# A change to a kernel

A Trainium2 kernel in raw Bass. Each change is traced through the code before it is run; then its result is given, and at the end why.

## The inputs

From the reference program:

~~~python
D_MODEL = 1024
BATCH = 1
SEQ = 512
DEPTH = 1
ATTN_WIDTH = 512
N_HEADS = 8
HEAD_DIM = 64
N_KV_GROUPS = 2
HEADS_PER_GROUP = N_HEADS // N_KV_GROUPS
KV_WIDTH = N_KV_GROUPS * HEAD_DIM
CMP_LEN = 32
CMP_STRIDE = 16
CMP_HIDDEN = 256
SEL_BLOCK = 64
SEL_TOPN = 16
WINDOW = 512
Q_BLOCK = 64
N_BRANCH = 3
ROPE_THETA = 10000.0
SSM_WIDTH = D_MODEL - ATTN_WIDTH
SSM_GROUP = 16
SSM_GROUPS = SSM_WIDTH // SSM_GROUP
SSM_STATE = 64
SSM_CHUNK = 128
DT_MIN = 1e-3
DT_MAX = 1e-1
EPS = 1e-6
IN_WIDTH = ATTN_WIDTH + 6 * KV_WIDTH + ATTN_WIDTH + N_BRANCH * N_HEADS + 2 * SSM_WIDTH
DEPTH_2 = 2
GRID_W = 64
NA_HEADS = 8
NA_HEAD_DIM = 64
NA_WIDTH = NA_HEADS * NA_HEAD_DIM
NA_WIN_R = 8
NA_WIN_C = 16
DA_HEADS = 4
DA_HEAD_DIM = 64
DA_V_DIM = 2 * DA_HEAD_DIM
DA_WIDTH = DA_HEADS * DA_V_DIM
MIX_WIDTH = NA_WIDTH + DA_WIDTH
IN_COLS = 4 * NA_WIDTH + 4 * DA_WIDTH
Q_BLOCK_2 = 128
T5_BUCKETS = 32
T5_MAX_EXACT = 8
T5_MAX_DIST = 128
NORM_EPS = 1e-6
SUBLN_EPS = 1e-5
def setup_inputs(seed=0):
    out = dict(first_inputs(seed))
    for name, value in second_inputs(seed + 1).items():
        if name != "x":
            out[name + "_2"] = value
    return out
def setup_inputs(seed=0):
    import zlib
    import numpy as np
    out = dict(_drawn_inputs(seed))
    spreads = {}
    factors = {'b_ada': 8.0,
     'norm_g': 8.0,
     'q_norm_g': 8.0,
     'k_cmp_norm_g': 8.0,
     'k_slc_norm_g': 8.0,
     'k_win_norm_g': 8.0,
     'cmp_pos_k': 8.0,
     'cmp_pos_v': 5.947,
     'cmp_w1_k': 3.843,
     'cmp_w2_k': 3.819,
     'ssm_a_re': 64.0,
     'ssm_a_im': 51.968,
     'ssm_log_dt': 64.0,
     'ssm_b_re': 64.0,
     'ssm_b_im': 64.0,
     'ssm_c_re': 64.0,
     'ssm_c_im': 60.88,
     'glu_b': 8.0,
     'norm_g_2': 6.3,
     'na_rpb_2': 7.061,
     'lambda_q2_2': 3.301,
     'subln_g_2': 8.0,
     'final_g_2': 28.415}
    for name, (base, spread) in spreads.items():
        noise = np.random.default_rng([zlib.crc32(name.encode()), seed]).standard_normal(out[name].shape)
        drawn = base * np.exp(spread * noise) if base else spread * noise
        out[name] = __import__('jax').numpy.asarray(drawn.astype(out[name].dtype))
    for name, factor in factors.items():
        out[name] = (out[name] * factor).astype(out[name].dtype)
    return out
~~~

## The kernel

This version passes the check below. Parts that the changes do not touch are left out, as marked.

~~~python
import math
from contextlib import ExitStack
import numpy as np
import concourse.bass as bass
from concourse import mybir
T = 512
D = 1024
P = 128
NT = T // P
KD = D // P
AW = 512
NH, HD, NG = 8, 64, 2
CL, CS, NCMP = 32, 16, 32
SG, SC, SN = 32, 16, 64
GP = SG // 2
LC = 8
NCH = T // LC
NAH, DAH, DAV = 8, 4, 128
GRID, GROWS = 64, 8
KCOL = [0, 8, 24, 32]
KW = 32 * GROWS
LAYERS = 2
SLOT = KD * 512
SLOTS = 2
ARENA = 24368
HC = 256
NEG = -1.0e30
EPS, SUB_EPS = 1e-6, 1e-5
SCALE = HD ** -0.5
GELU_A, GELU_B = math.sqrt(2.0 / math.pi), 0.044715
COLS = {}
ROWS = {}
CONS = {}
def _lay(table, names):
    at = 0
    for name, n in names:
        table[name] = (at, at + n)
        at += n
    return at
N_COLS = _lay(COLS, [("a_re", GP), ("a_im", GP), ("log_dt", GP), ("c", KD), ("norm_g", KD), ("b_ada", 2 * KD),
# ... lines 41 to 43 left out
N_ROWS = _lay(ROWS, [("q_g", HD), ("kc_g", HD), ("ks_g", HD), ("kw_g", HD), ("sub_g", LAYERS * DAV),
                     ("lq1", LAYERS * HD), ("lk1", LAYERS * HD), ("lq2", LAYERS * HD), ("lk2", LAYERS * HD)])
N_CONS = _lay(CONS, [("ident", P), ("causal", T), ("cmask", NT * NCMP), ("cos", NT * 32), ("sin", NT * 32),
                     ("chunk", NCH), ("power", LC + 1)])
def build(nc, io):
    fp32 = mybir.dt.float32
    fp32r = mybir.dt.float32r
    ALU = mybir.AluOpType
    ACT = mybir.ActivationFunctionType
    AX = mybir.AxisListType
    ADD, SUB, MUL, MAX, MIN = ALU.add, ALU.subtract, ALU.mult, ALU.max, ALU.min
    ctx = ExitStack()
    with ctx:
        def sb(name, n, parts=P):
            return ctx.enter_context(nc.sbuf_tensor(name, [parts, n], fp32))
        def sb2(name, n, dtype=fp32):
            return second.enter_context(nc.sbuf_tensor(name, [P, n], dtype))
        def sem(name):
            return ctx.enter_context(nc.semaphore(name))
        def cut(view, **dims):
            return view.rearrange("p (" + " ".join(dims) + ") -> p " + " ".join(dims), **dims)
# ... lines 65 to 73 left out
        with ExitStack() as first:
            sb1 = lambda name, n: first.enter_context(nc.sbuf_tensor(name, [P, n], fp32))
# ... lines 76 to 97 left out
        bank = [ctx.enter_context(nc.psum_tensor(f"bank{i}", [P, 512], fp32)) for i in range(8)]
        u_dram = nc.dram_tensor("u_dram", (AW, LC, NCH), fp32, kind="Internal").ap()
        y_dram = nc.dram_tensor("y_dram", (AW, LC, NCH), fp32, kind="Internal").ap()
        def col(name):
            return cols[:, COLS[name][0]:COLS[name][1]]
        def row(name):
            return rows[:, ROWS[name][0]:ROWS[name][1]]
        def con(name):
            return cons[:, CONS[name][0]:CONS[name][1]]
        x = cut(x_t[:, :], i=NT, f=D)
        hT = cut(hT_t[:, :], k=KD, t=T)
# ... lines 109 to 112 left out
        ident = con("ident")
        at = [0]
        def take(n):
            at[0] += n
            return arena[:, at[0] - n:at[0]]
# ... lines 118 to 135 left out
        mix = cut(cl[:, 0:2048], i=NT, f=AW)
        za = cut(cl[:, 2048:4096], i=NT, f=AW)
# ... lines 138 to 147 left out
        mod_row = soft[0:1, 0:2 * D]
# ... lines 149 to 160 left out
        def stat(n):
            sm_at[0] += n
            assert sm_at[0] <= 640
            return small[:, sm_at[0] - n:sm_at[0]]
# ... lines 165 to 185 left out
        hid, hid_t = pw[:, 0:256], pw[:, 256:512]
        spent = cols[:, COLS["b_re"][0]:COLS["c_im"][1]]
        vdup = cut(spent[:, 0:512], k=2, g=NG, m=P)
        vblk = cut(spent[:, 512:1024], g=NG, f=256)
        S = {n: sem(n) for n in (
# ... lines 191 to 202 left out
        def wide(w, c0, n):
            return w[:, c0:c0 + n].rearrange("(k p) n -> p k n", p=P)
# ... lines 205 to 217 left out
        chunks += [[((KD, 512, 0, 512), wide(io["w_out"], 512 * c, 512))] for c in range(2)]
        def slot(c, k, n):
            o = (c % SLOTS) * SLOT
            return cut(ring[:, o:o + k * n], k=k, n=n)
        def landed(c):
            return 16 * sum(len(chunks[j]) for j in range(c % SLOTS, c + 1, SLOTS))
        CH_U, CH_K, CH_W1, CH_Q, CH_KW, CH_ZS, CH_ZA, CH_GATE, CH_GLU, CH_WO = 4, 5, 6, 8, 9, 10, 11, 12, 14, 15
        UNITS1 = [(i, b, h) for i in range(NT) for b in range(2) for h in range(NH)]
        UNITS_NA = [(i, h) for h in range(NAH) for i in range(NT)]
        UNITS_DA = [(i, h) for h in range(DAH) for i in range(NT)]
        U_DA = [len(UNITS1) + l * (len(UNITS_NA) + len(UNITS_DA)) for l in range(LAYERS)]
        U_NA = [u + len(UNITS_DA) for u in U_DA]
        ST_DA = [len(UNITS1) + l * (len(UNITS_NA) + 2 * len(UNITS_DA)) for l in range(LAYERS)]
        ST_NA = [s + 2 * len(UNITS_DA) for s in ST_DA]
        def unit_of(step):
            if step < len(UNITS1):
                return step
            for l in range(LAYERS):
                if step < ST_NA[l]:
                    return U_DA[l] + (step - ST_DA[l]) // 2
                if step < ST_NA[l] + len(UNITS_NA):
                    return U_NA[l] + step - ST_NA[l]
        PT_U, PT_KC, PT_KV, PT_Q, PT_KW, PT_ZS, PT_ZA, PT_B2 = 0, 4, 6, 10, 14, 18, 22, 26
        HCS = 20
        KINDS = ("v", "g", "q", "k")
        KIND_COL = {"q": 0, "k": 1, "v": 2, "g": 3}
        def half_chunk(n):
            l, j = divmod(n, HCS)
            if j >= 16:
                return wide(w2out[l], (j - 16) * HC, HC)
            c0 = 2048 * (j < 8) + 512 * KIND_COL[KINDS[j // 2 % 4]]
            return wide(w2in[l], c0 + (j % 2) * HC, HC)
        def pt2(l, j):
            return PT_B2 + 32 * l + 2 * j
        FIRST = [(0, 0), (1, 0), (0, 1), (1, 1)] + [(j, a) for j in range(2, 8) for a in range(2)]
        SECOND = [(j, a) for j in range(8, 16) for a in range(2)]
        OUTS = [(16, 0), (16, 1), (17, 0), (17, 1), (18, 0), (19, 0), (18, 1), (19, 1)]
        def half_used(n):
            l, j = divmod(n, HCS)
            if j >= 16:
                return S["wo_done"], 8 * (l + 1) + OUTS.index((j, 1)) + 1
            return S["proj_done"], pt2(l, 0) + (FIRST + SECOND).index((j, 1)) + 1
        LOADS = NAH + DAH
        def bias_load(l, half, h):
            return LOADS * l + (h if half else DAH + h)
        def bias_read(n):
            l, h = divmod(n, LOADS)
            return ST_DA[l] + 2 * NT * (h + 1) if h < DAH else ST_NA[l] + NT * (h - DAH + 1)
        LAG, LAG_O = 3, 5
        S_BANKS = [6, 7, 0, 1]
        EARLY = 2
        MIX_AT = 2 * KD + 2
        ROW_BANKS = [(4, 5), (0, 1), (4, 5), (6, 7)]
        def mix_bank(m):
            return bank[4 + m] if m < 4 else bank[4 + m % 2]
        def prob_of(k):
            return prob[:, k % 4, :] if k < len(UNITS1) else prob2[:, k % 8, :]
        def probT_of(u):
            return probT[:, u % 2, :] if u < len(UNITS1) else probT2[:, u % 4, :]
        block = ctx.enter_context(nc.Block())
        @block.sync
        def _(sp):
# ... lines 280 to 282 left out
            for c, parts in enumerate(chunks):
                if c >= SLOTS:
                    sp.wait_ge(S["w_free"], c - SLOTS + 1)
                for (k, n, a, b), src in parts:
                    sp.dma_start(slot(c, k, n)[:, :, a:b], src).then_inc(arrive[c % SLOTS], 16)
            for n in range(HCS * LAYERS):
                if n >= 2:
# ... lines 290 to 299 left out
        def _(pool):
            steps = [0]
            def settle(ins):
                ins.then_inc(S["pool_step"], 1)
                steps[0] += 1
                pool.wait_ge(S["pool_step"], steps[0])
            def inv_root(n, mean, eps, done, parts=P, at_=0):
                sl = (slice(0, parts), slice(at_, at_ + n))
                settle(pool.tensor_scalar(ss[sl], ss[sl], 1.0 / mean, eps, MUL, ADD))
                pool.tensor_tensor(rstd[sl], ss[sl], mhalf[sl], ALU.pow).then_inc(S[done], 1)
# ... lines 310 to 317 left out
            settle(pool.tensor_copy(x2[:, 0, 0, T:T + 2 * CS:2], col("pos_k")))
            pool.tensor_copy(x2[:, 1, 0, T:T + 2 * CS:2], col("pos_v")).then_inc(S["x2_zero"], 1)
            pool.wait_ge(S["proj_evac"], PT_U + 4)
            pool.dma_start(u_dram.rearrange("(f p) s n -> p f (s n)", p=P), cut(uT, f=4, t=T)).then_inc(S["u_out"], 16)
            pool.wait_ge(S["u_out"], 16)
# ... lines 323 to 346 left out
            def load_bias(n):
                l, h = divmod(n, LOADS)
                if n >= 2:
                    pool.wait_ge(S["scores_taken"], bias_read(n - 2))
                src = io["t5_bias"][h] if h < DAH else io["na_bias"][l, h - DAH]
                pool.dma_start(bias_ring[:, n % 2, 0:src.shape[-1]], src).then_inc(bias_in[n % 2], 16)
            def x_rstd(r, parts):
                sums = cut(ssq, c=4, i=NT)
                for a in range(2):
                    pair = slice(2 * a, 2 * a + 2)
                    pool.wait_ge(S["n_stats"], 2 * r + a + 1)
                    if parts == 4:
                        settle(pool.tensor_tensor(sums[:, 0:2, pair], sums[:, 0:2, pair], sums[:, 2:4, pair], ADD))
                    settle(pool.tensor_tensor(ss[:, pair], sums[:, 0, pair], sums[:, 1, pair], ADD))
                    inv_root(2, D, EPS, "n_rstd", at_=2 * a)
# ... lines 362 to 377 left out
        def _(act):
            steps = [0]
            def settle(ins):
                ins.then_inc(S["act_step"], 1)
                steps[0] += 1
                act.wait_ge(S["act_step"], steps[0])
# ... lines 384 to 409 left out
            for c in range(4):
                act.wait_ge(S["ada_done"], c + 1)
                act.activation(mod_row[:, c * 512:(c + 1) * 512], bank[c][0:1, :], ACT.Copy).then_inc(S["mod_row"], 1)
            act.wait_ge(S["mod_ready"], 1)
            act.wait_ge(S["xT_evac"], 2 * NT)
# ... lines 415 to 417 left out
            def proj(p):
                act.wait_ge(S["proj_done"], p + 1)
                return bank[p % 4]
            for f in range(4):
                src = proj(PT_U + f)[:, :].rearrange("p (n s) -> p s n", s=LC)
                act.activation(cut(uT[:, f * T:(f + 1) * T], s=LC, n=NCH), src, ACT.Copy).then_inc(S["proj_evac"], 1)
            act.wait_ge(S["x2_zero"], 1)
            for s in range(2):
                src = proj(PT_KC + s)
                for g in range(NG):
                    act.activation(x2[0:HD, s, g, 0:T], src[g * HD:(g + 1) * HD, :], ACT.Copy)
                    ins = act.activation(x2[HD:P, s, g, 0:T - 1], src[g * HD:(g + 1) * HD, 1:T], ACT.Copy)
                ins.then_inc(S["proj_evac"], 1)
            for i in range(NT):
                src = proj(PT_KV + i)
                act.activation(kvs[:, i, :], src[:, 0:256], ACT.Copy).then_inc(S["proj_evac"], 1)
            act.wait_ge(S["cl_ready"], 1)
            for n in range(8):
# ... lines 436 to 446 left out
            for i in range(NT):
                src = proj(PT_Q + i)
                if i == 0:
                    act.wait_ge(S["u_out"], 16)
                act.activation(q_tok[:, i, :], src[:, :], ACT.Copy).then_inc(S["proj_evac"], 1)
            act.wait_ge(S["hid_ready"], 1)
            act.activation(hid_t, hid_t, ACT.Tanh, scale=GELU_A).then_inc(S["hid_tanh"], 1)
            for i in range(NT):
                src = proj(PT_KW + i)
                act.activation(kvw[:, i, :], src[:, 0:280], ACT.Copy).then_inc(S["proj_evac"], 1)
            act.wait_ge(S["kc_T"], 1)
            for u in range(2):
# ... lines 459 to 461 left out
            for n in range(4):
# ... lines 463 to 465 left out
                act.activation(dst, cut(bank[4 + n][:, :], a=8, n=NCH), ACT.Copy).then_inc(S["y_evac"], 1)
            act.wait_ge(S["proj_evac"], PT_KW + 4)
            act.activation(cut(gates, i=NT, f=24), kvw[:, :, 256:280], ACT.Tanh, scale=0.5).then_inc(S["gate_tanh"], 1)
            def move_zs(f):
                src = proj(PT_ZS + f)[:, :].rearrange("p (n s) -> p s n", s=LC)
                act.activation(cut(zsT[:, f, :], s=LC, n=NCH), src, ACT.Copy, scale=0.5)
                act.activation(cut(zth[:, f, :], s=LC, n=NCH), src, ACT.Tanh, scale=0.5).then_inc(S["proj_evac"], 1)
            def move_za(i):
                src = proj(PT_ZA + i)
                act.activation(za[:, i, :], src[:, :], ACT.Copy, scale=0.5)
                act.activation(prob[:, i, :], src[:, :], ACT.Tanh, scale=0.5).then_inc(S["proj_evac"], 1)
            def move_q(i):
                act.wait_ge(S["q_T"], i + 1)
                tok = slice(i * P, (i + 1) * P)
                act.activation(qTn[:, :, tok], cut(bank[4][:, :], h=4, t=P), ACT.Copy)
                act.activation(qTr[:, :, tok], cut(bank[5][:, :], h=4, t=P), ACT.Copy)
                act.activation(ksT[:, :, tok], cut(bank[6][:, 0:256], g=NG, t=P), ACT.Copy)
                act.activation(kwT[:, :, tok], cut(bank[6][:, 256:512], g=NG, t=P), ACT.Copy).then_inc(S["q_evac"], 1)
            for i in range(NT):
                for f in (2 * i % 4, 2 * i % 4 + 1):
# ... lines 486 to 494 left out
            for c in range(2):
                act.activation(gate_b[:, c * 512:(c + 1) * 512], bank[6 + c][:, :], ACT.Copy).then_inc(S["gate_ready"], 1)
            for n in range(2):
                act.wait_ge(S["cp_T"], n + 1)
                act.activation(probT[:, n, :], bank[2 + n][:, :], ACT.Copy).then_inc(S["cp_evac"], 1)
            for f in range(4):
                act.wait_ge(S["glu_done"], f + 1)
                act.activation(cut(uT, f=4, t=T)[:, f, :], bank[4 + f][:, :], ACT.Tanh, scale=0.5,
                               bias=glu_hb[:, f:f + 1]).then_inc(S["glu_tanh"], 1)
            def exp_step(k, width):
                act.wait_ge(S["scores_taken"], k + 1)
                p = prob_of(k)[:, 0:width]
                act.activation(p, p, ACT.Exp, scale=-1.0, bias=negm[:, k % 8:k % 8 + 1], accum_out=ssum[:, k % 8:k % 8 + 1])\
                    .then_inc(S["exp_done"], 1)
            def move_T(u, width):
                act.wait_ge(S["pT_done"], u + 1)
                deep = 2 if u < len(UNITS1) else 4
                if u >= deep:
                    act.wait_ge(S["o_done"], u - deep + 1)
                act.activation(probT_of(u)[:, 0:width], bank[2 + u % 2][:, 0:width], ACT.Copy).then_inc(S["pT_evac"], 1)
            act.wait_ge(S["co_done"], 1)
            n = len(UNITS1)
            for j in range(n + 2):
                if j < n:
                    exp_step(j, (UNITS1[j][0] + 1) * P)
                if j >= 2:
                    move_T(j - 2, (UNITS1[j - 2][0] + 1) * P)
            for f in range(4):
                act.wait_ge(S["mixT_done"], f + 1)
                act.activation(cut(hT[:, f, :], c=GRID, r=GROWS).rearrange("p c r -> p r c"),
                               cut(mix_bank(f)[:, :], r=GROWS, c=GRID), ACT.Copy).then_inc(S["mixT_evac"], 1)
            def mixT_hi(l, m, f, src):
                act.wait_ge(S["mixT_done"], 4 + KD * l + m + 1)
                act.activation(hT_hi[:, f, :], src, ACT.Copy).then_inc(S["mixT_evac"], 1)
            def split_hi(n, k=None):
                if n < HCS * LAYERS:
                    act.wait_ge(half_in[n % 2], 16 * (n // 2 + 1))
                    if n >= 2:
                        act.wait_ge(*half_used(n - 2))
                    ks = slice(0, KD) if k is None else slice(k, k + 1)
                    ins = act.activation(w_hi[:, n % 2, ks], raw_w[:, n % 2, ks], ACT.Copy)
                    if ks.stop == KD:
                        ins.then_inc(S["w_hi_ready"], 1)
            def square(ready, part, i, c0, n):
                act.wait_ge(S["x_ready"], ready)
                settle(act.activation(squares[:, i % 2, 0:n], x[:, i, c0:c0 + n], ACT.Square, accum_out=ssq[:, part * NT + i:part * NT + i + 1]))
            def rows_hi(r, i):
                for b in range(2):
                    act.wait_ge(S["xT_done"], 2 * (NT * (r + 1) + i) + b + 1)
                    act.activation(hT_hi[:, 4 * b:4 * b + 4, i * P:(i + 1) * P], cut(bank[ROW_BANKS[i][b]][:, :], k=4, t=P), ACT.Copy)\
                        .then_inc(S["xT_evac"], 1)
# ... lines 546 to 562 left out
            for l in range(LAYERS):
                for half in (1, 0):
# ... lines 565 to 567 left out
                    for t, (j, a) in enumerate(FIRST if half else SECOND):
# ... lines 569 to 575 left out
                        if kind == "q":
                            act.activation(qT2[:, 2 * hb + a, :], src[:, :], ACT.Copy, scale=SCALE).then_inc(S["proj_evac"], 1)
                        elif kind == "k":
                            act.activation(kT2[:, 2 * hb + a, :], src[:, :], ACT.Copy).then_inc(S["proj_evac"], 1)
                        elif kind == "v":
                            if not half:
                                lo_, hi_ = (slice(0, 2), slice(1, 2)) if a == 0 else (slice(2, 3), slice(0, 2))
                                act.activation(v_mid[0:64, lo_, f], pair[64:P, 0:2 - a], ACT.Copy)
                                act.activation(v_mid[64:P, slice(0, 1) if a == 0 else slice(1, 3), f], pair[0:64, hi_], ACT.Copy)
                            act.activation(v2[:, toks, f], pair, ACT.Copy).then_inc(S["proj_evac"], 1)
                        else:
                            act.activation(y2[:, toks, half * 512 + hb * HC:half * 512 + (hb + 1) * HC], pair, ACT.Copy, scale=0.5)
                            act.activation(tanh2[:, toks, f], pair, ACT.Tanh, scale=0.5).then_inc(S["proj_evac"], 1)
                        if a and j % 8 < 7:
                            split_hi(HCS * l + j + 2)
# ... lines 591 to 593 left out
                    for j in range(len(units) + (LAG_O if half else LAG)):
# ... lines 595 to 599 left out
                        if half and j >= LAG_O:
# ... lines 601 to 603 left out
                            act.activation(o_all[:, i, h, :], bank[4 + (u0 + m) % 2][:, 0:DAV], ACT.Copy,
                                           scale=rinv_0[:, m % 8:m % 8 + 1]).then_inc(S["o_used"], 1)
                        if 1 <= j <= KD:
                            split_hi(HCS * l + 8 * (2 - half) + 1, j - 1)
# ... lines 608 to 611 left out
                def squares_of(t):
                    j, a = OUTS[t]
                    for i in range(2 * a, 2 * a + 2):
                        square(8 * (l + 1) + t + 1, j - 16, i, (j - 16) * HC, HC)
                norm_stats(l + 1, squares_of, HCS * (l + 1))
        @block.tensor
        def _(pe):
            def arrived(c):
                pe.wait_ge(arrive[c % SLOTS], landed(c))
            def freed(ins):
                ins.then_inc(S["w_free"], 1)
            def mm(out, lhsT, rhs, first, last):
                return pe.matmul(out, lhsT, rhs, start=first, stop=last)
            for i in range(NT):
                pe.wait_ge(S["params_in"], 48)
                pe.wait_ge(S["xn_ready"], i + 1)
                for b in range(2):
                    if i:
                        pe.wait_ge(S["xT_evac"], 2 * i + b - 1)
                    for k in range(4):
                        ins = pe.transpose(bank[6 + b][:, k * P:(k + 1) * P], xn[:, i % 2, (4 * b + k) * P:(4 * b + k + 1) * P], ident)
                    ins.then_inc(S["xT_done"], 1)
            pe.wait_ge(S["c_silu"], 1)
            for c in range(4):
                arrived(c)
                w = slot(c, KD, 512)
                for k in range(KD):
                    ins = mm(bank[c][0:1, :], csl[:, k:k + 1], w[:, k, :], k == 0, k == KD - 1)
                ins.then_inc(S["ada_done"], 1)
                pe.wait_ge(S["ada_done"], c + 1)
                pe.sem_inc(S["w_free"], 1)
            pe.wait_ge(S["mod_row"], 4)
            for k in range(2 * KD):
                ins = mm(bank[4][:, k:k + 1], mod_row[:, k * P:(k + 1) * P], ident[0:1, 0:1], True, True)
            ins.then_inc(S["mod_cols"], 1)
            def proj(p, lhsT, rhs, n, kt=KD):
                if p >= 4:
                    pe.wait_ge(S["proj_evac"], p - 3)
                for k in range(kt):
                    ins = mm(bank[p % 4][:, 0:n], lhsT(k), rhs(k), k == 0, k == kt - 1)
                ins.then_inc(S["proj_done"], 1)
            def proj_T(p, w, f0):
                proj(p, lambda k: w[:, k, f0:f0 + P], lambda k: hT[:, k, :], T)
            def proj_tok(p, w, i, f0, n):
                proj(p, lambda k: hT[:, k, i * P:(i + 1) * P], lambda k: w[:, k, f0:f0 + n], n)
            def used(p):
                pe.wait_ge(S["proj_done"], p)
                pe.sem_inc(S["w_free"], 1)
# ... lines 660 to 700 left out
            ins.then_inc(S["v_done"], 1)
            pe.wait_ge(S["proj_evac"], PT_KV + 4)
            for s in range(2):
                arrived(CH_W1 + s)
# ... lines 705 to 713 left out
                pe.wait_ge(S["hid_evac"], s + 1)
                for m in range(2):
                    o = 2 * s + m
                    ins = pe.transpose(bank[4][:, o * 66:(o + 1) * 66], hid_tok[:, o * P:(o + 1) * P], ident[0:66, 0:66])
            ins.then_inc(S["hidT_done"], 1)
            arrived(CH_Q)
            for i in range(NT):
                proj_tok(PT_Q + i, slot(CH_Q, KD, 512), i, 0, 512)
            used(PT_Q + 4)
            pe.wait_ge(S["hid_gelu"], 1)
            w2k, w2v = (cut(col(n), k=2, d=HD) for n in ("w2_k", "w2_v"))
            hk = cut(hid, s=2, m=2, j=64)
            for m in range(2):
                ins = mm(bank[5][0:64, 0:HD], hk[:, 0, m, :], w2k[:, m, :], m == 0, m == 1)
            ins.then_inc(S["kc_done"], 1)
            for g in range(NG):
                for m in range(2):
                    ins = mm(bank[6][:, g * HD:(g + 1) * HD], vdup[:, m, g, :], w2v[:, m, :], m == 0, m == 1)
            ins.then_inc(S["vc_done"], 1)
            arrived(CH_KW)
            for i in range(NT):
                proj_tok(PT_KW + i, slot(CH_KW, KD, 280), i, 0, 280)
            used(PT_KW + 4)
            pe.wait_ge(S["kc_ready"], 1)
            pe.transpose(bank[5][:, 0:64], kc_sb[0:64, 0:P], ident[0:64, 0:64]).then_inc(S["kc_T"], 1)
            pe.wait_ge(S["vblk_ready"], 1)
            pe.wait_ge(S["kc_evac"], 1)
            pe.wait_ge(S["toe_in"], 16 * LC)
            pe.wait_ge(S["state_ready"], 1)
            st = cut(tmp_c, g=SG, n=NCH)
            for n in range(4):
# ... lines 745 to 774 left out
            pe.wait_ge(S["q_evac"], NT)
            pe.wait_ge(S["proj_evac"], PT_ZA + 4)
            for i in range(NT):
                for h in range(4):
# ... lines 779 to 816 left out
            pe.wait_ge(S["co_used"], 1)
            def score(k, lhsT, rhs, width):
                if k >= 4:
                    pe.wait_ge(S["scores_taken"], k - 3)
                mm(bank[S_BANKS[k % 4]][:, 0:width], lhsT, rhs, True, True).then_inc(S["scores_done"], 1)
            def turn(u, src, blocks, ready, count):
                pe.wait_ge(S[ready], count)
                if u >= 2:
                    pe.wait_ge(S["pT_evac"], u - 1)
                for b in range(blocks):
                    ins = pe.transpose(bank[2 + u % 2][:, b * P:(b + 1) * P], src[:, b * P:(b + 1) * P], ident)
                ins.then_inc(S["pT_done"], 1)
            def weigh(u, values, width, blocks):
                pe.wait_ge(S["pT_evac"], u + 1)
                if u >= 2:
                    pe.wait_ge(S["o_used"], u - 1)
                for b in range(blocks):
                    ins = mm(bank[4 + u % 2][:, 0:width], probT_of(u)[:, b * P:(b + 1) * P], values(b), b == 0, b == blocks - 1)
                ins.then_inc(S["o_done"], 1)
            n = len(UNITS1)
# ... lines 837 to 850 left out
            def mix_T(src, f, m):
                for i in range(NT):
                    ins = pe.transpose(mix_bank(m)[:, i * P:(i + 1) * P], src[:, i, f * P:(f + 1) * P], ident)
                ins.then_inc(S["mixT_done"], 1)
            def rows_T(r, i):
                pe.wait_ge(S["xn_ready"], NT * (r + 1) + i + 1)
                for b in range(2):
                    if i == 2:
                        pe.wait_ge(S["xT_lo"], 2 * NT * r + b + 1)
                    for k in range(4):
                        ins = pe.transpose(bank[ROW_BANKS[i][b]][:, k * P:(k + 1) * P], xn[:, i % 2, (4 * b + k) * P:(4 * b + k + 1) * P], ident)
                    ins.then_inc(S["xT_done"], 1)
            pe.wait_ge(S["mix_ready"], 1)
            for f in range(4):
                mix_T(mix, f, f)
            pe.wait_ge(S["mixT_evac"], 4)
            pe.wait_ge(S["ssm_ready"], 4)
            for t in range(8):
                c, i = divmod(t, 4)
                if i == 0:
                    arrived(CH_WO + c)
                if t >= 2:
                    pe.wait_ge(S["x_ready"], t - 1)
                for k in range(KD):
                    ins = mm(bank[6 + t % 2][:, :], hT[:, k, i * P:(i + 1) * P], slot(CH_WO + c, KD, 512)[:, k, :], k == 0, k == KD - 1)
                ins.then_inc(S["wo_done"], 1)
                if t == 6:
                    rows_T(0, 0)
                    rows_T(0, 1)
                if i == 3:
                    pe.wait_ge(S["wo_done"], t + 1)
                    pe.sem_inc(S["w_free"], 1)
            def mm3(out, a_hi, a_lo, b_hi, b_lo):
                for k in range(KD):
                    mm(out, a_hi(k), b_hi(k), k == 0, False)
                    mm(out, a_lo(k), b_hi(k), False, False)
                    ins = mm(out, a_hi(k), b_lo(k), False, k == KD - 1)
                return ins
            def tile_T(out, n, a):
                w = [lambda k, v=v: v[:, n % 2, k, a * P:(a + 1) * P] for v in (w_hi, w_lo)]
                return mm3(out[:, :], *w, lambda k: hT_hi[:, k, :], lambda k: hT_lo[:, k, :])
            def tile_tok(out, n, a, between=None):
                for b in range(2):
                    if b and between:
                        between()
                    tok = slice((2 * a + b) * P, (2 * a + b + 1) * P)
                    ins = mm3(out[:, b * HC:(b + 1) * HC], lambda k: hT_hi[:, k, tok], lambda k: hT_lo[:, k, tok],
                              lambda k: w_hi[:, n % 2, k, :], lambda k: w_lo[:, n % 2, k, :])
                return ins
            for l in range(LAYERS):
                for half in (1, 0):
                    k0, u0 = (ST_DA if half else ST_NA)[l], (U_DA if half else U_NA)[l]
                    pe.wait_ge(S["scores_taken"], k0)
                    pe.wait_ge(S["pT_evac"], u0)
                    if not half:
                        pe.wait_ge(S["o_used"], u0)
                    units = UNITS_DA if half else UNITS_NA
                    n = len(units)
                    def score_2(e):
                        if half:
                            i, h = units[e // 2]
                            hf = slice(e % 2 * HD, (e % 2 + 1) * HD)
                            score(k0 + e, qT2[hf, h, i * P:(i + 1) * P], kT2[hf, h, :], T)
                        else:
                            i, h = units[e]
                            hf = slice((h % 2) * HD, (h % 2 + 1) * HD)
                            at_ = KCOL[i] * GROWS
                            score(k0 + e, qT2[hf, h // 2, i * P:(i + 1) * P], kT2[hf, h // 2, at_:at_ + KW], KW)
                    for t, (j, a) in enumerate(FIRST if half else SECOND):
                        p = pt2(l, 8 * (1 - half)) + t
                        pe.wait_ge(S["w_split"], HCS * l + j + 1)
                        pe.wait_ge(S["proj_evac"], p - 3)
                        if half and t in (0, 2):
                            pe.wait_ge(S["xT_lo"], 2 * NT * l + 4 * (a + 1))
# ... lines 925 to 932 left out
                            pe.wait_ge(S["yb_ready"], l + 1)
                        if 10 <= j < 14 and a:
                            mix_T(y2, j - 6, j - 10)
                        if t == 14:
                            pe.wait_ge(S["proj_evac"], p)
                            if not half:
                                pe.wait_ge(S["mixT_moved"], 4 * (l + 1))
                            for e in range(EARLY):
                                score_2(e)
                    pe.wait_ge(S["proj_evac"], pt2(l, 8 * (2 - half)))
                    for j in range(n + LAG_O):
                        for e in range((1 + half) * j, min((1 + half) * (j + 1), (1 + half) * n)):
                            if e >= EARLY:
                                score_2(e)
                        if LAG <= j < n + LAG:
                            m = j - LAG
                            if half:
                                turn(u0 + m, prob_of(k0 + 2 * m), NT, "mixed", l * n + m + 1)
                            else:
                                turn(u0 + m, prob_of(k0 + m), KW // P, "exp_done", k0 + m + 1)
                        if j >= LAG_O:
# ... lines 954 to 957 left out
                            else:
                                src, b0 = ((v2, 0), (v_mid, 0), (v_mid, 1), (v2, 2))[i]
                                weigh(u0 + m, lambda b: src[:, b0 + b, h // 2 * P:(h // 2 + 1) * P], P, KW // P)
                pe.wait_ge(S["mix_ready"], 2 + l)
                for f in range(4):
                    if f >= 2:
# ... lines 964 to 971 left out
                    tile_tok(bank[6 + t % 2], HCS * l + j, a, rows).then_inc(S["wo_done"], 1)
        @block.vector
        def _(dve):
            steps = [0]
            def settle(ins):
                ins.then_inc(S["vec_step"], 1)
                steps[0] += 1
                dve.wait_ge(S["vec_step"], steps[0])
            def tt(out, a, b, op):
                settle(dve.tensor_tensor(out, a, b, op))
            def ts(out, a, s1_, s2_, op0, op1):
                settle(dve.tensor_scalar(out, a, s1_, s2_, op0, op1))
            def stt(out, a, s, b, op0, op1):
                settle(dve.scalar_tensor_tensor(out, a, s, b, op0, op1))
            def wide_b(v, n):
                return v.unsqueeze(2).to_broadcast([v.shape[0], v.shape[1], n])
            def mid_b(v, n):
                return v.unsqueeze(1).to_broadcast([v.shape[0], n, v.shape[1]])
# ... lines 990 to 995 left out
            tt(zi, col("a_im"), s1, MUL)
            dve.tensor_tensor(zr, col("a_re"), s1, MUL).then_inc(S["zr_ready"], 1)
            for l in range(LAYERS):
                sl = slice(l * HD, (l + 1) * HD)
# ... lines 1000 to 1010 left out
            INV, MAGIC = 1.0 / (2 * math.pi), 1.5 * 2 ** 23
# ... lines 1012 to 1014 left out
            def wrap(a, k, shift=0.0):
                ts(k, a, INV, shift * INV, MUL, ADD)
                ts(k, k, MAGIC, None, ADD, ALU.bypass)
                ts(k, k, MAGIC, None, SUB, ALU.bypass)
                for c in (C1, C2, C3):
                    stt(a, k, -c, a, MUL, ADD)
                if shift:
                    ts(a, a, shift, None, ADD, ALU.bypass)
                ts(a, a, 3.1415925, -3.1415925, MIN, MAX)
# ... lines 1024 to 1091 left out
            def four(v, n, inner):
                return v.rearrange("p (g j c) -> p g j c", g=GP, j=n, c=inner)
            def powers(v, n):
                return v[:, 0:n, :].rearrange("p j g -> p g j").unsqueeze(3).to_broadcast([P, GP, n, SC])
            def over(v, n):
                return cut(v, g=GP, c=SC).unsqueeze(2).to_broadcast([P, GP, n, SC])
# ... lines 1098 to 1126 left out
            H = GP * NCH // 2
# ... lines 1128 to 1160 left out
            def gelu_in(dst, src):
                tt(dst, src, src, MUL)
                ts(dst, dst, GELU_B, 1.0, MUL, ADD)
# ... lines 1164 to 1236 left out
            ts(gates, gates, 0.5, 0.5, MUL, ADD)
            dve.wait_ge(S["proj_evac"], PT_ZA + 4)
            stt(cl[:, 2048:4096], soft[:, 0:2048], 1.0, cl[:, 2048:4096], ADD, MUL)
            stt(w_re, tmp_c, 1.0, w_re, ADD, MUL)
# ... lines 1241 to 1269 left out
            dve.wait_ge(S["co_used"], 1)
            def take_scores(k, width, bias, scale):
                dve.wait_ge(S["scores_done"], k + 1)
                first = k < len(UNITS1)
                last = k - (4 if first else 8)
                if last >= (0 if first else len(UNITS1)):
                    dve.wait_ge(S["pT_done"], unit_of(last) + 1)
                dve.tensor_tensor_reduce(prob_of(k)[:, 0:width], bank[S_BANKS[k % 4]][:, 0:width], bias, -scale, 3.0e38, ADD, MIN,
                                         negm[:, k % 8:k % 8 + 1]).then_inc(S["scores_taken"], 1)
            def out_1(u):
                i, br, h = UNITS1[u]
                dve.wait_ge(S["o_done"], u + 1)
                r = slice(u % 8, u % 8 + 1)
                settle(dve.reciprocal(rinv[:, r], ssum[:, r]))
                tt(rg[:, r], rinv[:, r], gt[:, i, h, 1 + br:2 + br], MUL)
                o = mix[:, i, h * HD:(h + 1) * HD]
                dve.scalar_tensor_tensor(o, bank[4 + u % 2][:, (h // 4) * HD:(h // 4 + 1) * HD], rg[:, r], o, MUL, ADD).then_inc(S["o_used"], 1)
            n = len(UNITS1)
            causal = con("causal")
            for j in range(n + 4):
                if j < n:
                    width = (UNITS1[j][0] + 1) * P
                    take_scores(j, width, causal[:, T - width:T], SCALE)
                if j >= 4:
                    out_1(j - 4)
            dve.wait_ge(S["o_used"], n)
            dve.tensor_tensor(mix, mix, za, MUL).then_inc(S["mix_ready"], 1)
            def split_lo(n, k=None):
                if n < HCS * LAYERS:
                    dve.wait_ge(S["w_hi_ready"], n + 1)
                    ks = slice(0, KD) if k is None else slice(k, k + 1)
                    ins = dve.tensor_tensor(w_lo[:, n % 2, ks], raw_w[:, n % 2, ks], w_hi[:, n % 2, ks].bitcast(fp32), SUB)
                    if ks.stop == KD:
                        ins.then_inc(S["w_split"], 1)
            def mixT_lo(l, m, f, src):
                dve.wait_ge(S["mixT_evac"], 4 + KD * l + m + 1)
                dve.tensor_tensor(hT_lo[:, f, :], src, hT_hi[:, f, :].bitcast(fp32), SUB).then_inc(S["mixT_lo"], 1)
            dve.wait_ge(S["x_back"], 16 * NT)
            dve.wait_ge(S["gate_ready"], 2)
            def norm_rows(r, a):
                dve.wait_ge(S["gain_in"], 16 * (r + 1))
                dve.wait_ge(S["n_rstd"], 2 * r + a + 1)
                for i in range(2 * a, 2 * a + 2):
                    if r == LAYERS:
                        dve.scalar_tensor_tensor(x[:, i, :], x[:, i, :], rstd[:, i:i + 1], gain, MUL, MUL).then_inc(S["out_ready"], 1)
                    else:
                        dve.wait_ge(S["xT_done"], 2 * (NT * (r + 1) + i - 1))
                        dve.scalar_tensor_tensor(xn[:, i % 2, :], x[:, i, :], rstd[:, i:i + 1], gain, MUL, MUL).then_inc(S["xn_ready"], 1)
            def rows_lo(r, i):
                for b in range(2):
                    dve.wait_ge(S["xT_evac"], 2 * (NT * (r + 1) + i) + b + 1)
                    at_ = (slice(4 * b, 4 * b + 4), slice(i * P, (i + 1) * P))
                    dve.tensor_tensor(hT_lo[:, at_[0], at_[1]], cut(bank[ROW_BANKS[i][b]][:, :], k=4, t=P),
                                      hT_hi[:, at_[0], at_[1]].bitcast(fp32), SUB).then_inc(S["xT_lo"], 1)
            def residual(r, add, n):
                for t in range(8):
                    add(t)
                    if r and t in (1, 3):
                        split_lo(n - 2 + t // 2)
                    if t == 5:
                        norm_rows(r, 0)
                    if t >= 6 and r < LAYERS:
                        split_lo(n + t - 6)
                        if t == 6:
                            rows_lo(r, 0)
                            rows_lo(r, 1)
                norm_rows(r, 1)
                if r < LAYERS:
                    rows_lo(r, 2)
                    rows_lo(r, 3)
            def add_1(r):
                c, i = r // 4, r % 4
                dve.wait_ge(S["wo_done"], r + 1)
                t = prob[:, r % 2, :]
                tt(t, bank[6 + r % 2][:, :], gate_b[:, c * 512:(c + 1) * 512], MUL)
                xs = x[:, i, c * 512:(c + 1) * 512]
                dve.tensor_tensor(xs, t, xs, ADD).then_inc(S["x_ready"], 1)
            residual(0, add_1, 0)
            for l in range(LAYERS):
                for half in (1, 0):
                    u0, k0 = (U_DA if half else U_NA)[l], (ST_DA if half else ST_NA)[l]
                    for j in range(8 * (1 - half), 8 * (2 - half)):
                        if j % 8 < 7:
                            split_lo(HCS * l + j + 2)
                        if j % 8 == 3:
                            dve.wait_ge(S["proj_evac"], pt2(l, j + 1))
                            for i in range(NT):
                                g = y2[:, i, half * 512:(half + 1) * 512]
# ... lines 1358 to 1360 left out
                    def combine(j):
                        k = k0 + 2 * j
                        dve.wait_ge(S["exp_done"], k + 2)
                        r0, r1_ = (slice((k + t) % 8, (k + t) % 8 + 1) for t in range(2))
                        dve.reciprocal(rinv_0[:, j % 8:j % 8 + 1], ssum[:, r0])
                        settle(dve.reciprocal(rinv[:, r1_], ssum[:, r1_]))
                        stt(rg[:, r1_], ssum[:, r0], lam[:, l:l + 1], rinv[:, r1_], MUL, MUL)
                        p0, p1 = prob_of(k), prob_of(k + 1)
                        dve.scalar_tensor_tensor(p0, p1, rg[:, r1_], p0, MUL, ADD).then_inc(S["mixed"], 1)
                    def out_2(j):
                        i, h = units[j]
                        u = u0 + j
                        dve.wait_ge(S["o_done"], u + 1)
                        k = k0 + j
                        r = slice(k % 8, k % 8 + 1)
                        settle(dve.reciprocal(rinv[:, r], ssum[:, r]))
                        o = y2[:, i, h * HD:(h + 1) * HD]
                        dve.scalar_tensor_tensor(o, bank[4 + u % 2][:, (h % 2) * HD:(h % 2 + 1) * HD], rinv[:, r], o, MUL, MUL).then_inc(S["o_used"], 1)
                    for j in range(n + LAG_O):
                        if j < n:
# ... lines 1381 to 1397 left out
                    if half:
                        dve.wait_ge(S["o_used"], U_DA[l] + len(UNITS_DA))
                        of = o_all.rearrange("p i h e -> p (i h) e")
                        sqv = soft[:, 0:2048].rearrange("p (r e) -> p r e", e=DAV)
# ... lines 1402 to 1409 left out
                        dve.tensor_tensor(yb, o_all.rearrange("p i h e -> p i (h e)"), yb, MUL).then_inc(S["yb_ready"], 1)
                dve.wait_ge(S["o_used"], U_NA[l] + len(UNITS_NA))
                dve.sem_inc(S["mix_ready"], 1)
                for f in range(4):
                    mixT_lo(l, 4 + f, f, bank[4 + f % 2][:, :])
                def add_2(t):
                    j, a = OUTS[t]
                    dve.wait_ge(S["wo_done"], 8 * (l + 1) + t + 1)
                    xs = x[:, 2 * a:2 * a + 2, (j - 16) * HC:(j - 15) * HC]
                    dve.tensor_tensor(xs, cut(bank[6 + t % 2][:, :], i=2, f=HC), xs, ADD).then_inc(S["x_ready"], 1)
                residual(l + 1, add_2, HCS * (l + 1))
def t5_bucket(rel):
    a = np.abs(rel)
    edges = np.array([math.ceil(8 * 16 ** (k / 8) - 1e-9) for k in range(1, 8)])
    return np.where(rel > 0, 16, 0) + np.where(a < 8, a, 8 + (a[..., None] >= edges).sum(-1))
# ... lines 1425 to 1438 left out
def kernel(**inputs):
# ... lines 1440 to 1480 left out
    for name, v in arrays.items():
        sent[f"in_{name}"] = np.ascontiguousarray(v)
        io[name] = nc.dram_tensor(f"in_{name}", v.shape, mybir.dt.from_np(v.dtype), kind="ExternalInput").ap()
    io["out"] = nc.dram_tensor("out", (T, D), mybir.dt.float32, kind="ExternalOutput").ap()
# ... lines 1485 to 1488 left out
~~~

## The check

Each version is built for the chip and then run in the instruction-level simulator with its race detector on. The run must end, and the outputs must be finite and agree with the reference within bounds. A version can fail by a data race, a semaphore race, a deadlock, NaN or inf, wrong values, a read of memory that it has not written, or a refusal by the build. The simulator fills memory that was never written with NaN and refuses most reads of bytes that still belong to an earlier tile.

## Change 1, to the kernel above

~~~diff
--- before.py
+++ after.py
@@ -264,7 +264,7 @@
             l, h = divmod(n, LOADS)
             return ST_DA[l] + 2 * NT * (h + 1) if h < DAH else ST_NA[l] + NT * (h - DAH + 1)
         LAG, LAG_O = 3, 5
-        S_BANKS = [6, 7, 0, 1]
+        S_BANKS = [6, 7, 2, 3]
         EARLY = 2
         MIX_AT = 2 * KD + 2
         ROW_BANKS = [(4, 5), (0, 1), (4, 5), (6, 7)]
@@ -511,7 +511,7 @@
                 deep = 2 if u < len(UNITS1) else 4
                 if u >= deep:
                     act.wait_ge(S["o_done"], u - deep + 1)
-                act.activation(probT_of(u)[:, 0:width], bank[2 + u % 2][:, 0:width], ACT.Copy).then_inc(S["pT_evac"], 1)
+                act.activation(probT_of(u)[:, 0:width], bank[u % 2][:, 0:width], ACT.Copy).then_inc(S["pT_evac"], 1)
             act.wait_ge(S["co_done"], 1)
             n = len(UNITS1)
             for j in range(n + 2):
@@ -631,6 +631,11 @@
                     for k in range(4):
                         ins = pe.transpose(bank[6 + b][:, k * P:(k + 1) * P], xn[:, i % 2, (4 * b + k) * P:(4 * b + k + 1) * P], ident)
                     ins.then_inc(S["xT_done"], 1)
+            def mod_columns(c):
+                pe.wait_ge(S["mod_row"], c + 1)
+                for k in range(4 * c, 4 * c + 4):
+                    ins = mm(bank[4][:, k:k + 1], mod_row[:, k * P:(k + 1) * P], ident[0:1, 0:1], True, True)
+                return ins
             pe.wait_ge(S["c_silu"], 1)
             for c in range(4):
                 arrived(c)
@@ -638,12 +643,11 @@
                 for k in range(KD):
                     ins = mm(bank[c][0:1, :], csl[:, k:k + 1], w[:, k, :], k == 0, k == KD - 1)
                 ins.then_inc(S["ada_done"], 1)
+                if c:
+                    mod_columns(c - 1)
                 pe.wait_ge(S["ada_done"], c + 1)
                 pe.sem_inc(S["w_free"], 1)
-            pe.wait_ge(S["mod_row"], 4)
-            for k in range(2 * KD):
-                ins = mm(bank[4][:, k:k + 1], mod_row[:, k * P:(k + 1) * P], ident[0:1, 0:1], True, True)
-            ins.then_inc(S["mod_cols"], 1)
+            mod_columns(3).then_inc(S["mod_cols"], 1)
             def proj(p, lhsT, rhs, n, kt=KD):
                 if p >= 4:
                     pe.wait_ge(S["proj_evac"], p - 3)
@@ -720,18 +724,19 @@
             for i in range(NT):
                 proj_tok(PT_Q + i, slot(CH_Q, KD, 512), i, 0, 512)
             used(PT_Q + 4)
-            pe.wait_ge(S["hid_gelu"], 1)
-            w2k, w2v = (cut(col(n), k=2, d=HD) for n in ("w2_k", "w2_v"))
-            hk = cut(hid, s=2, m=2, j=64)
-            for m in range(2):
-                ins = mm(bank[5][0:64, 0:HD], hk[:, 0, m, :], w2k[:, m, :], m == 0, m == 1)
-            ins.then_inc(S["kc_done"], 1)
-            for g in range(NG):
-                for m in range(2):
-                    ins = mm(bank[6][:, g * HD:(g + 1) * HD], vdup[:, m, g, :], w2v[:, m, :], m == 0, m == 1)
-            ins.then_inc(S["vc_done"], 1)
             arrived(CH_KW)
             for i in range(NT):
+                if i == 2:
+                    pe.wait_ge(S["hid_gelu"], 1)
+                    w2k, w2v = (cut(col(n), k=2, d=HD) for n in ("w2_k", "w2_v"))
+                    hk = cut(hid, s=2, m=2, j=64)
+                    for m in range(2):
+                        ins = mm(bank[5][0:64, 0:HD], hk[:, 0, m, :], w2k[:, m, :], m == 0, m == 1)
+                    ins.then_inc(S["kc_done"], 1)
+                    for g in range(NG):
+                        for m in range(2):
+                            ins = mm(bank[6][:, g * HD:(g + 1) * HD], vdup[:, m, g, :], w2v[:, m, :], m == 0, m == 1)
+                    ins.then_inc(S["vc_done"], 1)
                 proj_tok(PT_KW + i, slot(CH_KW, KD, 280), i, 0, 280)
             used(PT_KW + 4)
             pe.wait_ge(S["kc_ready"], 1)
@@ -824,7 +829,7 @@
                 if u >= 2:
                     pe.wait_ge(S["pT_evac"], u - 1)
                 for b in range(blocks):
-                    ins = pe.transpose(bank[2 + u % 2][:, b * P:(b + 1) * P], src[:, b * P:(b + 1) * P], ident)
+                    ins = pe.transpose(bank[u % 2][:, b * P:(b + 1) * P], src[:, b * P:(b + 1) * P], ident)
                 ins.then_inc(S["pT_done"], 1)
             def weigh(u, values, width, blocks):
                 pe.wait_ge(S["pT_evac"], u + 1)
@@ -863,7 +868,6 @@
             pe.wait_ge(S["mix_ready"], 1)
             for f in range(4):
                 mix_T(mix, f, f)
-            pe.wait_ge(S["mixT_evac"], 4)
             pe.wait_ge(S["ssm_ready"], 4)
             for t in range(8):
                 c, i = divmod(t, 4)
@@ -871,8 +875,11 @@
                     arrived(CH_WO + c)
                 if t >= 2:
                     pe.wait_ge(S["x_ready"], t - 1)
-                for k in range(KD):
-                    ins = mm(bank[6 + t % 2][:, :], hT[:, k, i * P:(i + 1) * P], slot(CH_WO + c, KD, 512)[:, k, :], k == 0, k == KD - 1)
+                for m in range(KD):
+                    k = (m + 4) % KD
+                    if m == 4 and t == 0:
+                        pe.wait_ge(S["mixT_evac"], 4)
+                    ins = mm(bank[t % 2][:, :], hT[:, k, i * P:(i + 1) * P], slot(CH_WO + c, KD, 512)[:, k, :], m == 0, m == KD - 1)
                 ins.then_inc(S["wo_done"], 1)
                 if t == 6:
                     rows_T(0, 0)
@@ -939,8 +946,9 @@
                                 pe.wait_ge(S["mixT_moved"], 4 * (l + 1))
                             for e in range(EARLY):
                                 score_2(e)
-                    pe.wait_ge(S["proj_evac"], pt2(l, 8 * (2 - half)))
                     for j in range(n + LAG_O):
+                        if j == 3 - half:
+                            pe.wait_ge(S["proj_evac"], pt2(l, 8 * (2 - half)))
                         for e in range((1 + half) * j, min((1 + half) * (j + 1), (1 + half) * n)):
                             if e >= EARLY:
                                 score_2(e)
@@ -1292,8 +1300,11 @@
                     take_scores(j, width, causal[:, T - width:T], SCALE)
                 if j >= 4:
                     out_1(j - 4)
-            dve.wait_ge(S["o_used"], n)
-            dve.tensor_tensor(mix, mix, za, MUL).then_inc(S["mix_ready"], 1)
+                    if (j - 3) % (2 * NH) == 0:
+                        i = UNITS1[j - 4][0]
+                        dve.wait_ge(S["o_used"], j - 3)
+                        ins = dve.tensor_tensor(mix[:, i, :], mix[:, i, :], za[:, i, :], MUL)
+            ins.then_inc(S["mix_ready"], 1)
             def split_lo(n, k=None):
                 if n < HCS * LAYERS:
                     dve.wait_ge(S["w_hi_ready"], n + 1)
@@ -1341,7 +1352,7 @@
                 c, i = r // 4, r % 4
                 dve.wait_ge(S["wo_done"], r + 1)
                 t = prob[:, r % 2, :]
-                tt(t, bank[6 + r % 2][:, :], gate_b[:, c * 512:(c + 1) * 512], MUL)
+                tt(t, bank[r % 2][:, :], gate_b[:, c * 512:(c + 1) * 512], MUL)
                 xs = x[:, i, c * 512:(c + 1) * 512]
                 dve.tensor_tensor(xs, t, xs, ADD).then_inc(S["x_ready"], 1)
             residual(0, add_1, 0)
~~~

### Trace

**Step 1, the hunks in order.**
- `S_BANKS` goes from 6,7,0,1 to 6,7,2,3, so scores use banks 2 and 3.
- `move_T` (ScalarE) reads `bank[u % 2]`, formerly `bank[2 + u % 2]`.
- `mod_columns(c)` is new: four bank 4 columns per call, gated by `mod_row` at c + 1. Its calls are interleaved into the `ada` loop, and `mod_cols` is incremented after call 3.
- The `kc`/`vc` matmuls (banks 5 and 6) move inside the KW loop at `i == 2`.
- `turn` (TensorE) writes `bank[u % 2]`.
- The `mixT_evac` wait for 4 moves from before `w_out` to `m == 4, t == 0`. The contraction starts at k = 4, and the output moves from `bank[6 + t % 2]` to `bank[t % 2]`.
- The full `proj_evac` wait in the layer loop moves to `j == 3 - half`.
- The product `mix * za` is done per row tile.
- `add_1` (VectorE) reads `bank[r % 2]`.

**Step 2, mod_columns.** For c = 0 there is no call. For c = 1, `mod_columns(0)` waits `mod_row` 1, which ScalarE gives after `ada_done` 1. For c = 3, `mod_columns(2)` waits 3. The last call waits 4, which needs `ada_done` 4, already issued. No cycle forms. Columns 4c..4c+3 read `mod_row[:, 512c : 512c+512]`, exactly the piece that ScalarE wrote. Each column in bank 4 is a start-and-stop matmul of its own, so a later start clears written-bits but not earlier data. TensorE finishes matmuls in program order, so the increment on the last one covers all 16.

**Step 3, kc and vc inside the KW loop.** Could TensorE block? KW tile 0 is p = 14 and waits `proj_evac` 11; tile 1 waits 12. Both come from ScalarE's Q moves. `hid_gelu` depends on `hid_tanh`, which ScalarE issues after all four Q moves (`proj_evac` 14) and before its KW moves, so it needs no KW tile. Tile 2 then waits 13. Banks 5 and 6 are not p % 4 banks. The chain closes at `act.wait_ge(S["hid_ready"], 1)`, whose producer on VectorE is partly left out.

**Step 4, scores and turns in the first attention.** Score k uses 6,7,2,3 with `scores_taken` at k - 3 before reuse. Turn u uses banks 0 and 1, with `pT_evac` at u - 1 before reuse, and `move_T` reads the same bank index. Weigh uses banks 4 and 5. The three sets are disjoint. On entry, banks 2 and 3 last held the `cp_T` output; its move fills `probT`. The consumers before `co_used` lie in lines left out, so the entry state of banks 0 to 3 is only partly visible.

**Step 5, the moved proj_evac wait.** `pt2(0, 0)` is 26, so t = 12, 13, 14, 15 use p = 38, 39, 40, 41, banks 2, 3, 0, 1. At t = 14 the line `pe.wait_ge(S["proj_evac"], p)` waits 40, which means t = 0..13 are evacuated. With half = 1, j = 1 issues e = 2 and 3 in banks 2 and 3, now free. They use h = 0, whose `kT2` piece came from j = 6, a = 0 at t = 12. The wait follows at j = 2, ahead of the first turn at j = 3 into bank 0. With half = 0 the base is 42, again 2 modulo 4; j = 2 issues e = 2 in bank 2, and the wait precedes the turn at j = 3. Closed by those two waits.

**Step 6, mix per row tile.** j - 3 is 16, 32, 48 and 64, with i = 0..3. The wait for `o_used` at j - 3 orders the `out_1` writes before the product. All four products sit on one in-order queue, and the increment is on the last, so `mix_ready` covers the earlier three.

**Step 7, the entry of w_out.** `mix_T` fills banks 4 to 7, so `w_out` in banks 0 and 1 no longer depends on the mixT moves. The first four trips at t = 0 use k = 4..7, which `ssm_ready` gates; k = 0..3 follow the `mixT_evac` wait. Banks 0 and 1 last held turns 62 and 63. Their moves precede `o_done`, hence `o_used` 64 and `mix_ready`. The start and stop flags follow m. The entry is ordered.

**Step 8, does anything else write banks 0 and 1 while w_out lives there?** After t = 6, TensorE issues `rows_T(0, 0)` and `rows_T(0, 1)`. `ROW_BANKS = [(4, 5), (0, 1), (4, 5), (6, 7)]` is unchanged, so `rows_T(0, 1)` transposes into banks 0 and 1. The output of t = 6 is in bank 0. In the version before, it was in bank 6, apart from row banks 0 and 1.

The waits ahead of that transpose are `x_ready` at 5 (at t = 6, covering adds 0..4), and `xn_ready` at 5 and then 6. There is no `x_ready` 7 wait.

VectorE's order in `residual(0, add_1, 0)` is `add(5)`, then at t = 5 `norm_rows(0, 0)`, then `add(6)`. `norm_rows(0, 0)` waits `n_rstd` 1 and `xT_done` 6 and 8, and the eight input transposes already gave the latter. It raises `xn_ready` to 5 and then 6. Only afterwards does `add(6)` wait `wo_done` 7 and read `bank[0]` over all 512 columns.

So `xn_ready` 6 releases the transpose into bank 0, and it is raised before VectorE has read tile 6 from bank 0. The release proves `add(5)` done, which clears bank 1, but says nothing about `add(6)`.

**Step 9, can another wait save it?** In `rows_T`, `if i == 2` is the only branch with `xT_lo`, and i is 1 here. The `x_ready` wait at t = 7, for 6, comes after the transposes in TensorE's stream and would still not cover add 6. VectorE's `rows_lo(0, 0)` comes after `add(6)` and gates nothing ahead of `rows_T(0, 1)`. TensorE writing bank 0 and VectorE reading it are unordered, on the same bytes. The Trainium skill's PSUM page says that a TensorE write and a VectorE read on one bank and quadrant are not arbitrated and raise a collision error; semaphores must order them by bank.

**Step 10, a second meeting.** At t = 7, `w_out` writes bank 1, which holds the second half of `rows_T(0, 1)`. ScalarE's `rows_hi` and VectorE's `rows_lo` read that half. The only wait at t = 7 ahead of its matmuls is `x_ready` 6, met by add 5, so those reads can also be overtaken. This is a second unordered pair.

**Step 11, later layers.** `tile_tok` still writes `bank[6 + t % 2]`, so the row banks 0 and 1 stay apart there. The first layer projections into banks 0 and 1 come at t = 2 and 3, behind `xT_lo` 8, after all of `add_1`.

**Step 12, weighing.** The hunks of steps 2, 3, 5, 6 and 7 close on visible lines, and step 4 is only partly visible. The fault of step 8 holds on every schedule as a missing order, and wrong or overwritten data would be its consequence. No wait cycle appears. The race detector is expected to report bank 0 between `rows_T(0, 1)` and `add_1(6)`, or bank 1 just after it.

Verdict before the run: it fails with a data race (chance of passing: 3 in 100).

### Result

The version failed with a data race.

~~~text
PsumBankConflict: PSUM bank conflict (core 0): DVE READ(bank0) and the earlier PE WRITE(bank0) both use PSUM bank 0, partitions 0-31, and nothing orders them: the earlier instruction is PE instruction #1105 and engine DVE is only synchronized with PE instructions through #1093.
Prior Instruction I-3634 :  PE Matmult out=[dt.float32@bank0_set+384:[[512, 128], [1, 128]]] in=[dt.float32@cons_set:[[1097, 128], [1, 128]], dt.float32@xn_t_set+1408:[[2176, 128], [1, 128]]] start_tensor_calc=True stop_tensor_calc=True is_transpose=True tile_size=(128, 128) tile_position=(0, 0)  update:S[xT_done]++1
Current Instruction I-9440 : DVE TensorTensor wait:S[wo_done]>=7 out=[dt.float32@soft_set:[[3072, 128], [1, 512]]] in=[dt.float32@bank0_set:[[512, 128], [1, 512]], dt.float32@gate_b_set+512:[[1024, 128], [1, 512]]] op=AluOpType.mult  update:S[vec_step]++1
~~~

## Trying a fix

Steps 8 and 9 found it: PE #1105 is a `rows_T(0, 1)` transpose writing bank 0 at column 384, and I-9440 is `add_1(6)` reading that bank after `wo_done` 7. Step 10's bank 1 pair shares the cause. Row tile 1 needs another pair: banks 2 and 3, free there once scores are taken.

~~~diff
--- before.py
+++ after.py
@@ -268,5 +268,5 @@
         EARLY = 2
         MIX_AT = 2 * KD + 2
-        ROW_BANKS = [(4, 5), (0, 1), (4, 5), (6, 7)]
+        ROW_BANKS = [(4, 5), (2, 3), (4, 5), (6, 7)]
         def mix_bank(m):
             return bank[4 + m] if m < 4 else bank[4 + m % 2]
~~~

`w_out` keeps banks 0 and 1, and row tile 1 leaves them. `mix_ready` orders the last score reads before the new writes. The new risk is the first projections of each layer, p = 26 and 58 onward, in banks 2 and 3: the `xT_lo` wait at t = 0 asks for `8 * l + 4`, which covers both reads of row tiles 0 and 1. Left-out lines and later hunks not yet run remain a modest risk. Chance of passing: 90 in 100.

The patched version passed the check.

The run confirms that banks 2 and 3 for row tile 1 cure both pairs of accesses; the patched version was not run on a chip. No wait is added and every hunk of the change stays. Placing the first layer projections in banks 2 and 3 rests on left-out lines, though the forecast states it as fact. Moving `w_out` and `add_1` back to banks 6 and 7 would also remove both pairs, but `mix_T` fills those banks, so a wait for `mixT_evac` at 3 at least, for the read of bank 6, would have to stand ahead of the first `w_out` matmul. That takes back part of the change.

## Why change 1 failed

The rule, from the Trainium skill's PSUM page and the message, is that accesses of two engines to one bank and quadrant need an order. Before the change, tile 6 of `w_out` lay in bank 6, apart from row banks 0 and 1, so `rows_T(0, 1)` needed no wait for its read. A chip is exposed to the collision; even without overlap in time, a transpose that came first replaces products `add_1` still needs.

The trace in hindsight. Step 8 decided it. One slip there: "the eight input transposes already gave the latter". The input loop issues 4 × 2 × 4 = 32 transposes; eight is the number of `xT_done` increments. The conclusion does not depend on it.

The second pair, in step 10, is not named by the message, but follows from the code. The patched version lacks it, because row tile 1 then lies in banks 2 and 3.

Steps 3 and 4 leaned on lines left out: the producer of `hid_ready` and the readers before `co_used`. Step 12 is therefore wrong to count step 3 among those that close on visible lines. Step 5 does not either, since the lines that choose the bank of a layer projection are left out, nor does step 7, since the producers of `ssm_ready` are not printed. Step 11 places the layer projections on the same left-out lines as step 5. The patched version's simulator pass found no fault there in that run.

To carry over. When a change moves a matmul output to other PSUM banks, check every other table that names those banks, here `ROW_BANKS`, and check that each writer's wait covers the last reader of the bank rather than an earlier event on the same engine.
